# A change to a kernel

A Trainium2 kernel in raw Bass. Each change is traced through the code before it is run; then its result is given, and at the end why.

## The inputs

From the reference program:

~~~python
D_MODEL = 1024
BATCH = 1
SEQ = 256
DEPTH = 1
NSA_HEADS = 8
NSA_KV_GROUPS = 2
NSA_HPG = NSA_HEADS // NSA_KV_GROUPS
NSA_HEAD_DIM = 64
CMP_LEN = 32
CMP_STRIDE = 16
CMP_HIDDEN = 256
SEL_BLOCK = 64
SEL_TOP_N = 16
N_LOCAL_SEL = 2
WINDOW = 512
Q_BLOCK = 128
RET_HEADS = 4
RET_QK_DIM = 128
RET_V_DIM = 256
RET_CHUNK = 128
ROPE_BASE = 10000.0
REL_BUCKETS = 32
REL_MAX_DIST = 128
N_GROUPS = 4
EXPERTS_PER_GROUP = 8
N_EXPERTS = N_GROUPS * EXPERTS_PER_GROUP
EXPERT_TOP_K = 2
EXPERT_FF = 256
EPS = 1e-6
NSA_Q_W = NSA_HEADS * NSA_HEAD_DIM
NSA_KV_W = NSA_KV_GROUPS * NSA_HEAD_DIM
RET_QK_W = RET_HEADS * RET_QK_DIM
RET_V_W = RET_HEADS * RET_V_DIM
SPLITS = (NSA_Q_W, 6 * NSA_KV_W, 3 * NSA_HEADS, RET_QK_W, RET_QK_W, RET_V_W, RET_V_W, D_MODEL, D_MODEL)
IN_PROJ_W = NSA_Q_W + 6 * NSA_KV_W + 3 * NSA_HEADS + 2 * RET_QK_W + 2 * RET_V_W + 2 * D_MODEL
kernel_name = 'hybrid_nsa_retention_hmoe_block'
_drawn_inputs = setup_inputs
def setup_inputs(seed: int = 0) -> dict:
    key = jax.random.key(seed)
    ks = jax.random.split(key, 24)
    f32 = jnp.float32
    def nrm(k, shape, scale):
        return jax.random.normal(k, shape, f32) * scale
    D = D_MODEL
    return {
        'x': nrm(ks[0], (BATCH, SEQ, D), 1.0),
        'rel_bias': nrm(ks[1], (REL_BUCKETS, NSA_HEADS), 0.5),
        'norm_mix': 1.0 + nrm(ks[2], (DEPTH, D), 0.01),
        'w_in': nrm(ks[3], (DEPTH, D, IN_PROJ_W), D ** -0.5),
        'cmp_pos_k': nrm(ks[4], (DEPTH, CMP_LEN, NSA_HEAD_DIM), 0.1),
        'cmp_k_w1': nrm(ks[5], (DEPTH, CMP_LEN * NSA_HEAD_DIM, CMP_HIDDEN), (CMP_LEN * NSA_HEAD_DIM) ** -0.5),
        'cmp_k_w2': nrm(ks[6], (DEPTH, CMP_HIDDEN, NSA_HEAD_DIM), CMP_HIDDEN ** -0.5),
        'cmp_pos_v': nrm(ks[7], (DEPTH, CMP_LEN, NSA_HEAD_DIM), 0.1),
        'cmp_v_w1': nrm(ks[8], (DEPTH, CMP_LEN * NSA_HEAD_DIM, CMP_HIDDEN), (CMP_LEN * NSA_HEAD_DIM) ** -0.5),
        'cmp_v_w2': nrm(ks[9], (DEPTH, CMP_HIDDEN, NSA_HEAD_DIM), CMP_HIDDEN ** -0.5),
        'ret_norm': 1.0 + nrm(ks[10], (DEPTH, RET_V_W), 0.01),
        'w_nsa_up': nrm(ks[11], (DEPTH, NSA_Q_W, D), NSA_Q_W ** -0.5),
        'w_ret_up': nrm(ks[12], (DEPTH, RET_V_W, D), RET_V_W ** -0.5),
        'w_out': nrm(ks[13], (DEPTH, D, D), D ** -0.5),
        'norm_ffn': 1.0 + nrm(ks[14], (DEPTH, D), 0.01),
        'w_router_group': nrm(ks[15], (DEPTH, D, N_GROUPS), D ** -0.5),
        'b_router_group': nrm(ks[16], (DEPTH, N_GROUPS), 0.01),
        'w_router_expert': nrm(ks[17], (DEPTH, D, N_EXPERTS), D ** -0.5),
        'b_router_expert': nrm(ks[18], (DEPTH, N_EXPERTS), 0.01),
        'moe_w_gate': nrm(ks[19], (DEPTH, N_EXPERTS, D, EXPERT_FF), D ** -0.5),
        'moe_w_up': nrm(ks[20], (DEPTH, N_EXPERTS, D, EXPERT_FF), D ** -0.5),
        'moe_w_down': nrm(ks[21], (DEPTH, N_EXPERTS, EXPERT_FF, D), EXPERT_FF ** -0.5),
        'norm_final': 1.0 + nrm(ks[22], (D,), 0.01),
    }
def setup_inputs(seed=0):
    import zlib
    import numpy as np
    out = dict(_drawn_inputs(seed))
    spreads = {}
    factors = {'norm_mix': 3.205,
     'cmp_pos_k': 23.311,
     'ret_norm': 37.26,
     'b_router_group': 40.152,
     'b_router_expert': 32.336,
     'norm_final': 180.055,
     'cmp_pos_v': 63.527,
     'norm_ffn': 8.0}
    for name, (base, spread) in spreads.items():
        noise = np.random.default_rng([zlib.crc32(name.encode()), seed]).standard_normal(out[name].shape)
        drawn = base * np.exp(spread * noise) if base else spread * noise
        out[name] = jnp.asarray(drawn.astype(out[name].dtype))
    for name, factor in factors.items():
        out[name] = (out[name] * factor).astype(out[name].dtype)
    return out
~~~

## The kernel

This version passes the check below. Parts that the changes do not touch are left out, as marked.

~~~python
from contextlib import ExitStack
import numpy as np
import concourse.bass as bass
from concourse import mybir
F32 = mybir.dt.float32
U32 = mybir.dt.uint32
ALU = mybir.AluOpType
ACT = mybir.ActivationFunctionType
AX = mybir.AxisListType.X
P = 128
D, S = 1024, 256
KT = D // P
TT = S // P
# ... lines 14 to 21 left out
EPS = 1e-6
# ... lines 23 to 40 left out
def shape_tables():
    def onehot(dist):
        t = np.zeros((BUCKETS + 1, dist.size), np.float32)
# ... lines 44 to 72 left out
C_ROT = C_IO + NE
# ... lines 74 to 91 left out
GATHER_N, DOWN_C = ["G0.n", "G1.n"], ["O0.c", "O1.c"]
SEG = dict(first=GATHER_N, body=BATCH_C + GATHER_N + DOWN_C, last=BATCH_C + DOWN_C)
SEG_BANK0 = dict(first=len(BATCH_C) % 4, body=0, last=0)
SEG_N = {s: [sum((i + SEG_BANK0[s]) % 4 == b for i in range(len(js))) for b in range(4)] for s, js in SEG.items()}
ROUND_N = [SEG_N["first"][b] + (NB - 1) * SEG_N["body"][b] + SEG_N["last"][b] for b in range(4)]
NBANK = 8
# ... lines 98 to 105 left out
def build(nc, a, out):
    with ExitStack() as ctx:
        def sb(name, shape, dt=F32):
            return ctx.enter_context(nc.sbuf_tensor(name, shape, dt))
        def sem(name):
            return ctx.enter_context(nc.semaphore(name))
        bank = [ctx.enter_context(nc.psum_tensor(f"bank{i}", [P, 512], F32)) for i in range(NBANK)]
        full = [sem(f"full{i}") for i in range(NBANK)]
        emptied = [sem(f"emptied{i}") for i in range(NBANK)]
        def ps(job):
            return bank[PLACE[job][0]]
# ... lines 117 to 122 left out
        ring = sb("ring", [P, NSLOT * SLOT])
        x = sb("x", [P, TT, D])
        xs = sb("xs", [P, TT, D])
        def region(name, n=2048):
            return sb(name, [P, n])
        pair_a = region("hT_and_y", 4096)
        pair_b = region("vr_and_gr", 4096)
        r_kpad, r_qkT, r_X = region("keys"), region("qkT"), region("windows")
        hT = pair_a[:, 0:2048].rearrange("p (k t) -> p k t", k=KT)
        y = pair_a[:, 2048:4096].rearrange("p (t d) -> p t d", t=TT)
        vr = pair_b[:, 0:2048].rearrange("p (t d) -> p t d", t=TT)
        gr = pair_b[:, 2048:4096].rearrange("p (t d) -> p t d", t=TT)
        cst = sb("cst", [P, C_END])
        buckets = sb("buckets", [BUCKETS + 1, S + P])
        relb = sb("relb", [BUCKETS + 1, HEADS])
        vecs = sb("vecs", [NVEC, P])
        vecT = sb("vecT_sb", [P, NVEC])
        etab = sb("etab", [HEADS, 384])
        Tb = sb("Tb", [P, HEADS * S])
# ... lines 142 to 155 left out
        nsa = sb("nsa", [P, 6144])
# ... lines 157 to 160 left out
        hpart = sb("hidden_partial", [P, 2, CMP_HID])
        hid = sb("hid", [P, 128])
        hid2 = sb("hid2", [P, 128])
        hidv = sb("hidv", [P, 2, P])
        Kc = sb("Kc", [P, GROUPS, 2, NC16])
        Vc = small(HEADS, HD)
        Pc = small(TT, HEADS, NC16)
        PcT = small(S)
        sg = sb("sg", [P, TT, 24])
        st = sb("st", [P, 256])
        mneg = sb("mneg", [P, TT, HEADS, 2])
        mx = sb("mx", [P, TT, HEADS, 2])
        sums = sb("sums", [P, TT, HEADS, 2])
        coef = sb("coef", [P, TT, HEADS, 2])
        wr = sb("wr", [P, KT, NG + NE])
        rbias = sb("rbias", [P, NG + NE])
        comb = sb("comb", [P, TT, NE])
# ... lines 178 to 184 stand in the diff
        ri = sb("ri", [P, TT, 16], U32)
        nffn = yaT[:, :, :].rearrange("p a t -> p (a t)")
        nf = cst[:, C_ROT:C_ROT + D]
        rtmp = yaT[:, 0:2, :].rearrange("p a t -> p (a t)")
        bdram = nc.dram_tensor("bias_rows", (HEADS, 384), F32, kind="Internal").ap()
        ident = cst[:, C_ID:C_ID + P]
        flip = cst[:, C_J:C_J + P]
        maskc = cst[:, C_MC:C_MC + TT * NC16].rearrange("p (t c) -> p t c", t=TT)
        headmask = cst[:, C_HM:C_HM + HEADS]
        tri = cst[:, C_TRI:C_TRI + P]
# ... lines 195 to 203 left out
        PT = nsa[:, 3072:6144].rearrange("p (h b n) -> p h b n", h=4, b=2)
        gate = nsa[:, 0:2 * KT * S].rearrange("p (w k t) -> p w k t", w=2, k=KT)
        m0 = nsa[:, 0:4096]
        selG = m0[:, 0:256].rearrange("p (t e s) -> p t e s", t=TT, e=BE)
        selW = m0[:, 256:512].rearrange("p (t e s) -> p t e s", t=TT, e=BE)
        selWT = m0[:, 512:768]
        hg = m0[:, 768:1792].rearrange("p (k s) -> p k s", k=KT)
        gu_sb = m0[:, 1792:2816].rearrange("p (b n) -> p b n", b=2)
        o_sb = m0[:, 2816:3840].rearrange("p (h n) -> p h n", h=2)
        m1 = cst[:, C_ROT + D:C_ROT + D + 512].rearrange("p (a j f s) -> p a j f s", a=2, j=BE, f=2)
# ... lines 214 to 219 stand in the diff
            ("transposers_loaded", "cst_loaded", "bias_row_of_ones", "vecs_loaded", "tables_loaded", "small_loaded", "router_loaded", "nf_loaded"))
        s_x = [sem(f"x_loaded{t}") for t in range(TT)]
        s_plg = sem("pool_gelu_chain")
        s_slot = [sem(f"slot_loaded{i}") for i in range(NSLOT)]
        s_U = [sem(f"bias_rows_loaded{h}") for h in range(HEADS)]
        s_brow, s_out = sem("bias_rows_stored"), sem("out_stored")
        s_ms = sem("memsets_done")
        s_dv = sem("vector_chain")
        s_ac = sem("scalar_chain")
        s_xs = sem("xs_ready")
        s_rs, s_rstd = sem("variance_ready"), sem("rstd_ready")
        s_neg, s_exp, s_prob = sem("negmax_ready"), sem("exp_done"), sem("prob_ready")
        s_garg, s_th, s_hid = sem("gelu_arg"), sem("gelu_tanh"), sem("hidden_ready")
        s_Xb = sem("cmp_blocks_ready")
        s_cm, s_ce, s_pc = sem("cmp_max"), sem("cmp_exp"), sem("cmp_prob_ready")
        s_sg, s_gt = sem("branch_gates_tanh"), sem("swish_tanh")
        s_y = sem("ret_y_ready")
        s_mrg = sem("merged_ready")
        s_rm, s_re = sem("router_args"), sem("router_exps")
        s_gu = [sem(f"gate_up_loaded{j}") for j in range(BE)]
        s_dw = [[sem(f"down_half{h}_loaded{j}") for h in range(2)] for j in range(BE)]
        s_gu_res = [sem(f"resident_gate_up_loaded{j}") for j in range(NRES)]
        s_dw_res = [sem(f"resident_down_loaded{j}") for j in range(BE)]
        s_out1, s_out0_used = sem("out1_loaded"), sem("out0_used")
        s_sq, s_xn, s_xr, s_w = sem("squares_summed"), sem("x_normed"), sem("expert_input_done"), sem("selection_weights_ready")
        s_wr = sem("router_weights_scaled")
        s_nffn, s_nr = sem("ffn_norm_loaded"), sem("rounds_ready")
# ... lines 247 to 254 stand in the diff
            i = BLOCKS.index(block)
            return ring[:, (i % NSLOT) * SLOT:(i % NSLOT + 1) * SLOT]
        def loaded(block):
            if block == "out1":
                return s_out1, 16
            i = BLOCKS.index(block)
            return s_slot[i % NSLOT], 16 * (i // NSLOT + 1) + (16 * (PARTS0 - 1) if i % NSLOT == 0 else 0)
        def cols(block, n):
            return slot(block)[:, 0:KT * n].rearrange("p (k n) -> p k n", k=KT)
        w_in = a["w_in"][0].rearrange("(k p) n -> p k n", p=P)
# ... lines 265 to 279 left out
        GU = [b.rearrange("p (k w f) -> p k w f", k=KT, w=2) for b in (pair_a[:, :], slots[0], slots[1], slots[3])]
# ... lines 281 to 284 left out
        def place(seg, job, r, b=0):
            i = SEG[seg].index(job)
            k = (i + SEG_BANK0[seg]) % 4
            base = LAST_N[k] + i // 4
            if seg != "first":
                base += SEG_N["first"][k]
            if seg == "last":
                base += (NB - 1) * SEG_N["body"][k]
            return k, r * ROUND_N[k] + b * SEG_N["body"][k] + base
        def step_full(*at):
            k, n = place(*at)
            return full[k], n + 1
        def step_out(*at):
            k, n = place(*at)
            return emptied[k], n + 1
        def rounds(eng, body):
            body(0)
            eng.wait_ge(s_nr, 1)
            left = eng.value_load(nround_i[0:1, 0:1], min_val=1, max_val=ROUNDS)
            with eng.If(left > 1):
                with eng.Fori(1, ROUNDS) as r:
                    with eng.If(r < left):
                        body(r)
        block = ctx.enter_context(nc.Block())
        @block.sync
        def _(sp):
            for t in range(TT):
                sp.dma_start(x[:, t, :], a["x"][0, t * P:(t + 1) * P, :]).then_inc(s_x[t], 16)
            sp.dma_start(cst[:, 0:C_MC], a["packed"][:, 0:C_MC]).then_inc(s_cst, 16)
            def load(bi):
                b = BLOCKS[bi]
                if bi >= NSLOT:
                    sp.wait_ge(*is_full(LAST_USE[BLOCKS[bi - NSLOT]]))
                src, n = SRC[b]
                dst = cols(b, n) if n else slot(b).rearrange("p (k n) -> p k n", k=src.shape[1])
                sp.dma_start(dst, src).then_inc(loaded(b)[0], 16)
            for i in range(PARTS0):
                ks = slice(i * KT // PARTS0, (i + 1) * KT // PARTS0)
                sp.dma_start(cols("kv0", 512)[:, ks, :], SRC["kv0"][0][:, ks, :]).then_inc(s_slot[0], 16)
            load(1)
            sp.dma_start(cst[:, C_MC:C_END], a["packed"][:, C_MC:C_END]).then_inc(s_cst2, 16)
            load(2)
            load(3)
            sp.wait_ge(*is_emptied("btab"))
            sp.dma_start(bdram, etab[:, :]).then_inc(s_brow, 16)
            sp.wait_ge(s_brow, 16)
            for h in range(HEADS):
                src = bass.AP(bdram.tensor, h * 384, [[1, P], [1, S]])
                sp.dma_start(U[:, h * S:(h + 1) * S], src).then_inc(s_U[h], 16)
# ... lines 334 to 336 left out
            def load_gu(j, e):
                sp.dma_start(GU[j].rearrange("p k w f -> p (k w f)"), expert(gate_up_v, j, e)).then_inc(s_gu[j], 16)
            def load_dw(js, e):
                for h in range(2):
                    for j in js:
                        sp.dma_start(DW[j][:, h, :, :].rearrange("p k n -> p (k n)"),
                                     expert(down_v[:, h, :, :], j, e)).then_inc(s_dw[j][h], 16)
            def load_dw_res(j):
                sp.dma_start(DW_res[j].rearrange("p h k n -> p h (k n)"),
# ... lines 346 to 349 left out
            sp.wait_ge(*is_full("Y11"))
            load_dw((2, 3), 0)
            load_dw_res(0)
            sp.wait_ge(*is_full("PV3"))
            load_dw_res(3)
            load(BLOCKS.index("out0"))
            sp.wait_ge(s_y, TT)
            sp.dma_start(slot("out1").rearrange("p (k n) -> p k n", k=4), SRC["out1"][0]).then_inc(s_out1, 16)
            def vec(dst, src, s):
                sp.dma_start(dst, src.rearrange("(a n) -> a n", a=1).broadcast_to((P, D))).then_inc(s, 16)
            sp.wait_ge(*is_full("yrT3"))
            load_gu(0, 0)
            sp.wait_ge(*is_full("up7"))
            vec(nffn, a["norm_ffn"][0], s_nffn)
            vec(nf, a["norm_final"], s_nf)
            for j in range(1, BE):
                load_gu(j, 0)
            for j in range(NRES):
                if j == 0:
                    sp.wait_ge(s_out0_used, 1)
                else:
                    sp.wait_ge(*is_full("out3"))
                sp.dma_start(GU_res[j].rearrange("p k w f -> p (k w f)"), gate_up_v[BE + j]).then_inc(s_gu_res[j], 16)
            sp.wait_ge(s_seed, 1)
            sp.wait_ge(s_xn, TT)
            load_dw_res(1)
            sp.wait_ge(s_xr, TT)
# ... lines 377 to 383 stand in the diff
                def behind(b, job):
                    sp.wait_ge(*step_full("body", job, r, b))
                behind(0, "GU0.c")
                load_gu(0, 2 * BE)
                for j in range(NRES, BE):
                    behind(0, f"GU{j}.c")
                    load_gu(j, BE)
                behind(0, "O1.c")
                for j in range(1, NRES):
                    load_gu(j, 2 * BE)
                load_dw(range(BE), 2 * BE)
                for j in range(NRES, BE):
                    behind(1, f"GU{j}.c")
                    load_gu(j, 2 * BE)
                with sp.Fori(2, NB - 1) as b:
                    for j in range(BE):
                        behind(b, f"GU{j}.c")
                        load_gu(j, b * BE + BE)
# ... lines 402 to 415 stand in the diff
            pool.wait_ge(s_ms, 1)
            def rstd(n, col):
                pool.wait_ge(s_rs, n)
                pool.tensor_tensor(st[:, col + 32:col + 34], st[:, col:col + 2],
                                   st[:, 250:251].broadcast_to((P, 2)), ALU.pow).then_inc(s_rstd, 1)
            pool.memset(relb[:, :], 1.0).then_inc(s_relone, 1)
            rstd(1, 0)
            pool.memset(Kpad[:, :], 0.0)
            pool.memset(X[:, :, :, :], 0.0)
            pool.memset(Xb[:, :, :, :, :], 0.0)
# ... lines 426 to 432 stand in the diff
            pool.dma_start(wr[:, :, 0:NG], a["w_router_group"][0].rearrange("(k p) g -> p k g", p=P)).then_inc(s_rw, 16)
            pool.dma_start(wr[:, :, NG:NG + NE], a["w_router_expert"][0].rearrange("(k p) g -> p k g", p=P)).then_inc(s_rw, 16)
            pool.dma_start(rbias[:, 0:NG], a["b_router_group"].broadcast_to((P, NG))).then_inc(s_rw, 16)
            pool.dma_start(rbias[:, NG:NG + NE], a["b_router_expert"].broadcast_to((P, NE))).then_inc(s_rw, 16)
            pool.wait_ge(*is_emptied("kvcT"))
            pool.wait_ge(*is_emptied("vecT"))
            for i in range(2):
                for g in range(GROUPS):
                    win = X[:, i, g, :].rearrange("p (c u two) -> p u c two", u=8, two=2)
                    for hi in range(2):
                        ins = pool.tensor_tensor(Xb[:, i, 8 * hi:8 * hi + 8, g, 0:NCMP], win[:, :, hi:hi + NCMP, 0],
                                                 vecT[:, 24 + 16 * i + 8 * hi:32 + 16 * i + 8 * hi].unsqueeze(2).broadcast_to((P, 8, NCMP)), ALU.add)
            ins.then_inc(s_Xb, 1)
            k = [0]
            def link(ins):
                k[0] += 1
                ins.then_inc(s_plg, 1)
                pool.wait_ge(s_plg, k[0])
# ... lines 451 to 453 left out
            link(pool.tensor_scalar(hid2[:, :], hid2[:, :], 0.044715, 1.0, ALU.mult, ALU.add))
            pool.tensor_tensor(hid2[:, :], hid2[:, :], hid[:, :], ALU.mult).then_inc(s_garg, 1)
            pool.wait_ge(s_th, 1)
            link(pool.tensor_scalar(hid2[:, :], hid2[:, :], 1.0, 1.0, ALU.mult, ALU.add))
# ... lines 458 to 460 left out
                    c0 = 64 + n * 32 + g * 16
                    ins = pool.tensor_copy(hidv[:, n, g * 64:(g + 1) * 64].rearrange("p (h c) -> p h c", h=4),
                                           hid2[:, c0:c0 + 16].unsqueeze(1).broadcast_to((P, 4, 16)))
            ins.then_inc(s_hid, 1)
            for i in range(4):
                rstd(2 + i, 8 + 4 * i)
            for t in range(TT):
                pool.wait_ge(s_rs, 6 + t)
                pool.tensor_tensor(st[:, 36 + t:37 + t], st[:, 4 + t:5 + t], st[:, 250:251], ALU.pow).then_inc(s_rstd, 1)
            pool.wait_ge(s_nffn, 16)
# ... lines 471 to 482 stand in the diff
                b, n = PLACE[job]
                if n > 0:
                    pe.wait_ge(emptied[b], n)
                return bank[b]
            def done(job, ins):
                ins.then_inc(full[PLACE[job][0]], 1)
            def have(*jobs):
                for j in jobs:
                    pe.wait_ge(*is_emptied(j))
            def mm(o, l, r, s, e):
# ... lines 493 to 730 left out
            def add(q, l, r, s, e, w=512):
                return nc.tensor.matmul(bank[4 + q][:, 0:w], l, r, start=s, stop=e, skip_group_check=True)
            def seed(q):
                return add(q, ident, x[:, q // 2, (q % 2) * 512:(q % 2 + 1) * 512], True, False)
            for q in range(4):
                ins = seed(q)
            ins.then_inc(s_seed, 1)
            o = begin("pos")
            pe.wait_ge(s_M, TT)
# ... lines 740 to 745 left out
            def steps(seg, r, b, weights):
                def start(job):
                    k, n = place(seg, job, r, b)
                    pe.wait_ge(emptied[k], n)
                    return bank[k]
                def end(job, ins):
                    ins.then_inc(full[place(seg, job, r, b)[0]], 1)
                def out(job):
                    pe.wait_ge(*step_out(seg, job, r, b))
                def gather(n):
                    pe.wait_ge(s_sel, n * TT + TT)
                    for h in range(2):
                        o = start(f"G{h}.n")
                        for k in range(4):
                            for t in range(TT):
                                ins = mm(o[:, k * P:(k + 1) * P], xe[:, t, (4 * h + k) * P:(4 * h + k + 1) * P],
# ... lines 762 to 769 left out
                def gate_up(j):
# ... lines 771 to 773 left out
                    for kk in range(2):
                        if j == 0:
                            pe.wait_ge(*step_out("body", f"G{kk}.n", r, (NB - 1 if seg == "last" else b) - 1))
# ... lines 777 to 785 left out
                        ins = mm(o[:, q * C:(q + 1) * C], gu_sb[:, j % 2, q * P:(q + 1) * P], fold, True, True)
                    end(f"T{j}.c", ins)
                def down(h):
                    for j in range(BE):
                        pe.wait_ge(*weights[j][3][h])
                    o = start(f"O{h}.c")
                    for f in range(2):
                        for j in range(BE):
                            ins = mm(o[j * C:(j + 1) * C, :], hide[:, j, f, :],
                                     weights[j][1][:, h, f, :], f == 0, f == 1)
                    end(f"O{h}.c", ins)
# ... lines 797 to 803 stand in the diff
                    return
                gate_up(0)
                gate_up(1)
                turn(0)
                gate_up(2)
                turn(1)
                gate_up(3)
                turn(2)
                turn(3)
                weight_transposes(n)
                if seg == "body":
                    gather(n + 1)
# ... lines 816 to 824 stand in the diff
                    second = isinstance(b, int) and b == 1
                    ws = []
                    for j in range(BE):
                        def count(resident):
                            skipped = 1 if resident and not (isinstance(b, int) and b == 0) else 0
                            return (r * (NB - 1) if resident else r * NB) + (b - skipped) + 1
                        gu = (GU[j], (s_gu[j], count(j < NRES) * 16))
                        dw = (DW[j], [(s_dw[j][h], count(True) * 16) for h in range(2)])
                        if second and j < NRES:
                            gu = (GU_res[j], (s_gu_res[j], 16))
                        if second:
                            dw = (DW_res[j], [(s_dw_res[j], 16)] * 2)
                        ws.append((gu[0], dw[0], gu[1], dw[1]))
                    return ws
                steps("first", r, 0, None)
                for b in range(2):
                    steps("body", r, b, weights(b))
                with pe.Fori(2, NB - 1) as b:
# ... lines 843 to 851 stand in the diff
                act.wait_ge(*is_full(job))
                return ps(job)
            def freed(job, ins):
                ins.then_inc(emptied[PLACE[job][0]], 1)
            def norm_cols(pre, i, c0):
                o = take(f"{pre}{i}")
                act.wait_ge(*is_emptied("vecT"))
                for j in range(2):
                    k = 2 * i + j
                    ins = nc.scalar.activation(hT[:, k, :], o[:, j * S:(j + 1) * S], ACT.Copy, scale=vecT[:, c0 + k:c0 + k + 1])
                freed(f"{pre}{i}", ins)
            def copy(job, dst, src, scale=1.0):
                freed(job, nc.scalar.activation(dst, src, ACT.Copy, scale=scale))
# ... lines 865 to 884 left out
            nc.scalar.activation(sg[:, :, :], vwin[:, :, P:P + 24], ACT.Tanh, scale=0.5).then_inc(s_sg, 1)
# ... lines 886 to 891 left out
            def exps(h):
                act.wait_ge(s_neg, h + 1)
                for t in range(TT):
                    for b in range(2):
                        p = prob[:, h % 4, b, t * P:(2 * t + 1) * P] if t == 0 else prob[:, h % 4, b, P:384]
                        ins = nc.scalar.activation(p, p, ACT.Exp, bias=mneg[:, t, h, b:b + 1],
                                                   accum_out=sums[:, t, h, b:b + 1])
# ... lines 899 to 905 left out
            def swish(t, n):
                o = take(f"gr{n}{t}")
                nc.scalar.activation(gr[:, t, n * 512:(n + 1) * 512], o[:, :], ACT.Tanh, scale=0.5).then_inc(s_gt, 1)
# ... lines 909 to 928 left out
            nc.scalar.activation(hid2[:, :], hid2[:, :], ACT.Tanh, scale=0.7978845608028654).then_inc(s_th, 1)
# ... lines 930 to 934 left out
            for g in range(GROUPS):
                for r in range(2):
                    nc.scalar.activation(Kc[r * HD:(r + 1) * HD, g, r, :], o[r * HD:(r + 1) * HD, g * 16:(g + 1) * 16],
                                         ACT.Copy, scale=0.5).then_inc(s_ac, 1)
# ... lines 939 to 966 left out
            def merge_gate(w, i):
                j = f"g{'ab'[w]}{i}"
                o = take(j)
                freed(j, nc.scalar.activation(gate[:, w, 2 * i:2 * i + 2, :], o[:, :].rearrange("p (a t) -> p a t", a=2),
                                              ACT.Tanh, scale=0.5))
# ... lines 972 to 979 left out
            def squares(t, n):
                act.wait_ge(*is_emptied(f"out{2 * t + n}"))
                nc.scalar.activation(xe[:, t, n * 512:(n + 1) * 512], x[:, t, n * 512:(n + 1) * 512], ACT.Square,
                                     accum_out=st[:, 204 + 2 * t + n:205 + 2 * t + n]).then_inc(s_sq, 1)
            def normed(t):
                act.wait_ge(s_rstd, 6 + t)
                nc.scalar.activation(xe[:, t, :], x[:, t, :], ACT.Copy, scale=st[:, 36 + t:37 + t]).then_inc(s_xn, 1)
            def exps_router(t):
                act.wait_ge(s_rm, 2 * t + 1)
                nc.scalar.activation(rt[:, t, 110:114], rt[:, t, 40:44], ACT.Exp, bias=rt[:, t, 108:109],
                                     accum_out=rt[:, t, 109:110]).then_inc(s_re, 1)
# ... lines 991 to 1004 left out
            def steps(seg, r, b):
                def out_of(job, dst, src=slice(0, 512)):
                    k, _ = place(seg, job, r, b)
                    act.wait_ge(*step_full(seg, job, r, b))
                    nc.scalar.activation(dst, bank[k][:, src], ACT.Copy).then_inc(emptied[k], 1)
                def gathered():
                    out_of("G0.n", hg[:, 0:4, :].rearrange("p k s -> p (k s)"))
                def tanh(j):
                    job = f"T{j}.c"
                    act.wait_ge(*step_full(seg, job, r, b))
                    nc.scalar.activation(th_sb[:, j, :, :].rearrange("p f s -> p (f s)"), bank[place(seg, job, r, b)[0]][:, 0:2 * C],
                                         ACT.Tanh, scale=0.5).then_inc(s_tanh, 1)
                if seg == "first":
                    gathered()
                    return
                out_of("GU1.c", gu_sb[:, 1, :])
                tanh(0)
                tanh(1)
                out_of("GU3.c", gu_sb[:, 1, :])
                tanh(2)
                tanh(3)
                out_of("WT.c", selWT[:, :], slice(0, S))
# ... lines 1027 to 1032 stand in the diff
                    steps("body", r, b)
# ... lines 1034 to 1046 stand in the diff
            def link(ins):
                chain[0] += 1
                ins.then_inc(s_dv, 1)
                dve.wait_ge(s_dv, chain[0])
            V = nc.vector
            def take(job):
                dve.wait_ge(*is_full(job))
                return ps(job)
            def freed(job, ins):
                ins.then_inc(emptied[PLACE[job][0]], 1)
            def tsc(o, i, s1, s2, op0, op1):
                return V.tensor_scalar(o, i, s1, s2, op0, op1)
            def norm_cols(pre, i, c0):
                o = take(f"{pre}{i}")
                dve.wait_ge(*is_emptied("vecT"))
                for j in range(2):
                    k = 2 * i + j
                    ins = tsc(hT[:, k, :], o[:, j * S:(j + 1) * S], vecT[:, c0 + k:c0 + k + 1], None, ALU.mult, ALU.bypass)
                freed(f"{pre}{i}", ins)
            for t in range(TT):
                dve.wait_ge(s_x[t], 16)
                ins = V.tensor_tensor_reduce(xs[:, t, :], x[:, t, :], x[:, t, :], 1.0, 0.0, ALU.mult, ALU.add,
                                             st[:, 200 + t:201 + t])
            link(ins)
            tsc(st[:, 0:2], st[:, 200:202], 1.0 / D, EPS, ALU.mult, ALU.add).then_inc(s_rs, 1)
            dve.wait_ge(s_rstd, 1)
            for t in range(TT):
                tsc(xs[:, t, :], x[:, t, :], st[:, 32 + t:33 + t], None, ALU.mult, ALU.bypass).then_inc(s_xs, 1)
# ... lines 1075 to 1090 left out
            link(tsc(sg[:, :, :], sg[:, :, :], 1.0, 0.5, ALU.add, ALU.mult))
            dve.wait_ge(*is_full("xT3"))
            def rotate(nm, s, t):
# ... lines 1094 to 1100 left out
                freed(f"{nm}r{t}", V.tensor_tensor(q, q, tmp, ALU.add))
                dve.wait_ge(*is_emptied(f"{nm}r{t}"))
            def biased(h):
# ... lines 1104 to 1108 left out
                for t in range(TT):
# ... lines 1110 to 1112 left out
                    for b in range(2):
                        dst = prob[:, h % 4, b, 0:P] if t == 0 else prob[:, h % 4, b, P:384]
                        ins = V.tensor_tensor_reduce(dst, o[:, b * S:b * S + w], Tt[:, h, S - w:S], 1.0, -3e38, ALU.add, ALU.max,
# ... lines 1116 to 1119 left out
                tsc(mneg[:, :, h, :], mx[:, :, h, :], -1.0, None, ALU.mult, ALU.bypass).then_inc(s_neg, 1)
            def scaled(h):
# ... lines 1122 to 1125 left out
                for b in range(2):
                    for t in range(TT):
                        p = prob[:, h % 4, b, 0:P] if t == 0 else prob[:, h % 4, b, P:384]
                        ins = tsc(p, p, coef[:, t, h, b:b + 1], None, ALU.mult, ALU.bypass)
# ... lines 1130 to 1151 left out
            m16, s16 = st[:, 64:80], st[:, 80:96]
            def over_blocks(v):
                return v.unsqueeze(2).broadcast_to((P, TT * HEADS, NC16))
            for t in range(TT):
                j0 = (TT - 1 - t) * P + CMP_LEN - 1
                n = min(NCMP, (S - 1 - j0) // CMP_STRIDE + 1)
                ins = V.tensor_tensor(Pc[:, t, :, 0:n], o[:, t * P:(t + 1) * P].rearrange("p (h c) -> p h c", c=NC16)[:, :, 0:n],
                                      Tt[:, :, j0:j0 + (n - 1) * CMP_STRIDE + 1:CMP_STRIDE], ALU.add)
# ... lines 1160 to 1168 left out
            link(V.tensor_reduce(s16, p3, AX, ALU.add))
            link(tsc(s16, s16, 1e-30, None, ALU.max, ALU.bypass))
# ... lines 1171 to 1176 left out
            def swish(t, n):
# ... lines 1178 to 1181 left out
                freed(f"gr{n}{t}", V.scalar_tensor_tensor(g, g, 1.0, o[:, :], ALU.add, ALU.mult))
# ... lines 1183 to 1194 left out
            for i, (t, hp) in enumerate(((0, 0), (0, 1), (1, 0), (1, 1))):
                o = take(f"Y{t}{hp}")
                for j in range(2):
                    ins = V.bn_stats(st[:, 100 + 6 * j:106 + 6 * j], o[:, j * RV:(j + 1) * RV])
                link(ins)
                for j in range(2):
                    ins = V.bn_aggr(st[:, 120 + 2 * j:122 + 2 * j], st[:, 100 + 6 * j:106 + 6 * j])
                link(ins)
                tsc(st[:, 8 + 4 * i:10 + 4 * i], st[:, 120:124].rearrange("p (a b) -> p b a", b=2)[:, 1, :], EPS, None,
                    ALU.add, ALU.bypass).then_inc(s_rs, 1)
                dve.wait_ge(s_rstd, 2 + i)
# ... lines 1206 to 1208 left out
                for j in range(2):
                    ins = tsc(y[:, t, (2 * hp + j) * RV:(2 * hp + j + 1) * RV], o[:, j * RV:(j + 1) * RV],
                              st[:, 120 + 2 * j:121 + 2 * j], st[:, 40 + 4 * i + j:41 + 4 * i + j], ALU.subtract, ALU.mult)
# ... lines 1212 to 1219 left out
            for i in range(4):
                o = take(f"yrT{i}")
                for j in range(2):
                    k = 2 * i + j
                    ins = tsc(yrT[:, k, :], o[:, j * S:(j + 1) * S], vecT[:, 16 + k:17 + k], 0.5, ALU.mult, ALU.mult)
                freed(f"yrT{i}", ins)
            for i in range(KT):
# ... lines 1227 to 1230 left out
                V.scalar_tensor_tensor(gate[:, 0, i, :], gate[:, 0, i, :], 1.0, o[:, 0:S], ALU.add, ALU.mult)
                freed(f"up{i}", V.scalar_tensor_tensor(gate[:, 1, i, :], gate[:, 1, i, :], 1.0, o[:, S:2 * S], ALU.add, ALU.mult))
                dve.wait_ge(*is_emptied(f"up{i}"))
                V.tensor_tensor(gate[:, 0, i, :], gate[:, 0, i, :], gate[:, 1, i, :], ALU.add).then_inc(s_mrg, 1)
            dve.wait_ge(s_rw, 64)
            V.tensor_tensor(wr[:, :, :], wr[:, :, :], vecT[:, KT:2 * KT].unsqueeze(2).broadcast_to((P, KT, NG + NE)), ALU.mult).then_inc(s_wr, 1)
            def residual(t, n):
                o = take(f"out{2 * t + n}")
                xx = x[:, t, n * 512:(n + 1) * 512]
                freed(f"out{2 * t + n}", V.scalar_tensor_tensor(xx, o[:, :], 0.5, xx, ALU.mult, ALU.add))
            def variance(t):
                dve.wait_ge(s_sq, 2 * t + 2)
                link(V.tensor_tensor(st[:, 200 + t:201 + t], st[:, 204 + 2 * t:205 + 2 * t], st[:, 205 + 2 * t:206 + 2 * t], ALU.add))
                tsc(st[:, 4 + t:5 + t], st[:, 200 + t:201 + t], 1.0 / D, EPS, ALU.mult, ALU.add).then_inc(s_rs, 1)
# ... lines 1245 to 1247 left out
            def router(t):
                le = rt[:, t, 4:36].rearrange("p (g e) -> p g e", g=NG)
                masked = rt[:, t, 64:96].rearrange("p (g e) -> p g e", g=NG)
                dve.wait_ge(s_rstd, 6 + t)
                o = take(f"route{t}")
                link(V.scalar_tensor_tensor(rt[:, t, 40:44], o[:, 0:NG], st[:, 36 + t:37 + t], rbias[:, 0:NG], ALU.mult, ALU.add))
                freed(f"route{t}", V.scalar_tensor_tensor(rt[:, t, 4:36], o[:, NG:NG + NE], st[:, 36 + t:37 + t],
                                                          rbias[:, NG:NG + NE], ALU.mult, ALU.add))
                link(V.max(rt[:, t, 48:56], rt[:, t, 40:48]))
                tsc(rt[:, t, 108:109], rt[:, t, 48:49], -1.0, None, ALU.mult, ALU.bypass).then_inc(s_rm, 1)
                link(V.max_index(ri[:, t, 0:8], rt[:, t, 48:56], rt[:, t, 40:48]))
                link(V.tensor_copy(rt[:, t, 104:105], ri[:, t, 0:1]))
                link(tsc(rt[:, t, 60:64], iota[:, 0:NG], rt[:, t, 104:105], NEG, ALU.not_equal, ALU.mult))
                dve.wait_ge(*is_emptied(f"route{t}"))
                link(V.tensor_tensor(masked, le, rt[:, t, 60:64].unsqueeze(2).broadcast_to((P, NG, EPG)), ALU.add))
# ... lines 1263 to 1266 left out
                tsc(comb1[:, t, :], iota, rt[:, t, 104:105], None, ALU.is_equal, ALU.bypass)
                link(tsc(rt[:, t, 124:156], iota, rt[:, t, 105:106], None, ALU.is_equal, ALU.bypass))
                V.tensor_tensor(comb1[:, t, :], comb1[:, t, :], rt[:, t, 124:156], ALU.add).then_inc(s_M, 1)
# ... lines 1270 to 1280 left out
            dve.wait_ge(s_M, TT)
            link(tsc(posm[:, :, :], comb1[:, :, :], -1.0, 1e9, ALU.add, ALU.mult))
            o = take("pos")
            V.tensor_reduce(nround[:, 0:1], o[:, 2 * NE:3 * NE], AX, ALU.max)
            V.tensor_tensor(posm[:, :, :], o[:, 0:2 * NE].rearrange("p (t e) -> p t e", t=TT),
                            posm[:, :, :], ALU.add).then_inc(emptied[PLACE["pos"][0]], 1)
            dve.wait_ge(*is_emptied("pos"))
            def routing_weights():
                link(tsc(nround[:, 8:16], iota[:, 0:ROUNDS], -float(C), nround[:, 0:1], ALU.mult, ALU.add))
                link(tsc(nround[:, 8:16], nround[:, 8:16], 0.0, None, ALU.is_gt, ALU.bypass))
                link(V.tensor_reduce(nround[:, 1:2], nround[:, 8:16], AX, ALU.add))
                V.tensor_copy(nround_i[:, :], nround[:, 1:2]).then_inc(s_nr, 1)
                dve.wait_ge(s_re, 4)
                link(tsc(rt[:, :, 107:108], rt[:, :, 106:107], 1.0, None, ALU.add, ALU.bypass))
                link(V.tensor_tensor(rt[:, :, 107:108], rt[:, :, 107:108], rt[:, :, 109:110], ALU.mult))
                link(V.reciprocal(rt[:, :, 107:108], rt[:, :, 107:108]))
                link(tsc(rt[:, :, 120:121], rt[:, :, 107:108], 0.5, None, ALU.mult, ALU.bypass))
                link(V.tensor_tensor(rt[:, :, 121:122], rt[:, :, 120:121], rt[:, :, 106:107], ALU.mult))
                for t in range(TT):
                    ins = tsc(comb[:, t, :], iota, rt[:, t, 104:105], rt[:, t, 120:121], ALU.is_equal, ALU.mult)
                    ins = tsc(rt[:, t, 124:156], iota, rt[:, t, 105:106], rt[:, t, 121:122], ALU.is_equal, ALU.mult)
                link(ins)
                link(V.tensor_tensor(comb[:, :, :], comb[:, :, :], rt[:, :, 124:156], ALU.add))
            def steps(seg, r, b):
                n = r * NB + b
                def out_of(job, dst, src=slice(0, 512)):
                    k, _ = place(seg, job, r, b if seg == "body" else 0)
                    dve.wait_ge(*step_full(seg, job, r, b if seg == "body" else 0))
                    V.tensor_copy(dst, bank[k][:, src]).then_inc(emptied[k], 1)
                def gathered():
                    out_of("G1.n", hg[:, 4:8, :].rearrange("p k s -> p (k s)"))
                def hidden(j):
                    dve.wait_ge(s_tanh, n * BE + j + 1)
                    k, _ = place(seg, f"T{j}.c", r, 0)
                    h, t = (v[:, j, :, :].rearrange("p f s -> p (f s)") for v in (hide, th_sb))
                    V.scalar_tensor_tensor(h, t, 1.0, bank[k][:, 0:2 * C], ALU.add, ALU.mult).then_inc(s_hch, 1)
                    dve.wait_ge(s_hch, n * BE + j + 1)
                    V.tensor_tensor(h, h, bank[k][:, 2 * C:4 * C], ALU.mult).then_inc(emptied[k], 1)
# ... lines 1319 to 1329 left out
                if seg == "first":
                    if not isinstance(r, int):
                        V.tensor_scalar(posm[:, :, :], posm[:, :, :], -float(C), None, ALU.add, ALU.bypass).then_inc(s_shift, 1)
                        dve.wait_ge(s_shift, r)
                    select(0)
                    if isinstance(r, int):
                        routing_weights()
                    select_weights(n, 0)
                    gathered()
                    return
                out_of("GU0.c", gu_sb[:, 0, :])
                hidden(0)
                if seg == "body":
                    select(b + 1)
                out_of("GU2.c", gu_sb[:, 0, :])
                hidden(1)
                hidden(2)
                hidden(3)
                if seg == "body":
# ... lines 1349 to 1355 stand in the diff
                    steps("body", r, b)
# ... lines 1357 to 1375 stand in the diff
def expert_rows(gate, up, down):
    def by_row(w):
        return w[0].reshape(NE, KT, P, FF).transpose(0, 2, 1, 3)
    gate_up = np.stack([by_row(gate), by_row(up)], 3).reshape(NE, P, 2 * KT * FF)
    halves = down[0].reshape(NE, FF // P, P, 2, D // 2).transpose(0, 3, 2, 1, 4).reshape(NE, 2, P, D)
    return dict(moe_gate_up=gate_up, moe_down=halves)
def kernel(**inputs):
    import concourse.bacc as bacc
    from concourse.bass_utils import run_bass_kernel_spmd
    nc = bacc.Bacc("TRN2", target_bir_lowering=False, num_devices=1)
    arrays, aps = {}, {}
# ... lines 1387 to 1392 left out
    out = nc.dram_tensor("out_0", (1, S, D), F32, kind="ExternalOutput").ap()
# ... lines 1394 to 1396 left out
~~~

## The check

Each version is built for the chip and then run in the instruction-level simulator with its race detector on. The run must end, and the outputs must be finite and agree with the reference within bounds. A version can fail by a data race, a semaphore race, a deadlock, NaN or inf, wrong values, a read of memory that it has not written, or a refusal by the build. The simulator fills memory that was never written with NaN and refuses most reads of bytes that still belong to an earlier tile. The race detector takes semaphore waits and drains, with what follows from them, as order. Queue order serves between TensorE's matmuls and transposes, except in the row-tile case below; on another engine it does not order a compute instruction's write after an earlier compute instruction's read, whatever the distance. It also counts as data races, when nothing orders them, two engines on one PSUM bank and 32-partition quadrant, reads included; two matmuls from different row tiles of one tiling mode into one bank and quadrant; and two Pool instructions in which different Q7 cores both read or both write the same 16 partitions, the cores being counted from each operand's start partition. A wait on an engine's compute instruction covers its earlier compute instructions. Most reads of SBUF or PSUM bytes last written under another tensor's name are refused, padding included.

## Change 1, to the kernel above

~~~diff
--- before.py
+++ after.py
@@ -178,7 +178,6 @@
         comb1 = sb("member", [P, TT, NE])
         ones = sb("ones", [P, P])
         posm = sb("posm", [P, TT, NE])
-        zeros = sb("zeros", [P, P])
         nround = sb("nround", [P, 16])
         nround_i = sb("nround_i", [P, 1], mybir.dt.int32)
         rt = sb("rt", [P, TT, 160])
@@ -214,6 +213,8 @@
         hide, th_sb = m1[:, 0], m1[:, 1]
         h2T = nsa[:, 2048:4096].rearrange("p (k t) -> p k t", k=KT)
         xe = Tb[:, :].rearrange("p (t d) -> p t d", t=TT)
+        final = pair_a[:, 0:2048].rearrange("p (t d) -> p t d", t=TT)
+        squared = pair_a[:, 2048:4096].rearrange("p (t d) -> p t d", t=TT)
         U = y[:, :, :].rearrange("p t d -> p (t d)")
         qkr = xs[:, :, :].rearrange("p t (s d) -> p t s d", s=2)
         s_cst, s_cst2, s_relone, s_vec, s_tab, s_small, s_rw, s_nf = (sem(n) for n in
@@ -247,8 +248,11 @@
         s_sel, s_tanh = sem("selection_ready"), sem("expert_tanh")
         s_shift = sem("slots_shifted")
         s_hch = sem("expert_vector_chain")
-        s_M, s_seed, s_sum, s_fsq = sem("membership_ready"), sem("sums_seeded"), sem("sums_complete"), sem("final_squares")
-        s_fin, s_fq, s_flast = sem("final_ready"), sem("last_quarter_scaled"), sem("last_quarter_ready")
+        s_M, s_seed = sem("membership_ready"), sem("sums_seeded")
+        s_sum = [sem(f"sums_half{h}") for h in range(2)]
+        s_fsq = [sem(f"final_squares_half{h}") for h in range(2)]
+        s_xnf = [sem(f"final_weighted_half{h}") for h in range(2)]
+        s_fin, s_fq = sem("final_ready"), sem("third_quarter_ready")
         def slot(block):
             if block == "out1":
                 return pair_b[:, :]
@@ -377,7 +381,7 @@
             load_dw_res(2)
             def one_round(r):
                 if not isinstance(r, int):
-                    sp.wait_ge(*step_full("last", "O1.c", r - 1))
+                    sp.wait_ge(*step_out("last", "O1.c", r - 1))
                     for j in range(BE):
                         load_gu(j, 0)
                     load_dw(range(BE), 0)
@@ -402,14 +406,15 @@
                     behind(b, "O1.c")
                     load_dw(range(BE), b * BE + BE)
             rounds(sp, one_round)
-            for t in range(TT):
-                for n in range(2):
-                    if 2 * t + n < 3:
-                        sp.wait_ge(s_fin, 2 * t + n + 1)
-                    else:
-                        sp.wait_ge(s_flast, 1)
-                    sp.dma_start(out[0, t * P:(t + 1) * P, n * 512:(n + 1) * 512], xe[:, t, n * 512:(n + 1) * 512]).then_inc(s_out, 16)
-            sp.wait_ge(s_out, 64)
+            def store(t, w):
+                sp.dma_start(out[0, t * P:(t + 1) * P, w], final[:, t, w]).then_inc(s_out, 16)
+            sp.wait_ge(s_fin, 1)
+            store(0, slice(0, D))
+            sp.wait_ge(s_fq, 1)
+            store(1, slice(0, 512))
+            sp.wait_ge(s_fin, 2)
+            store(1, slice(512, D))
+            sp.wait_ge(s_out, 48)
         @block.gpsimd
         def _(pool):
             pool.memset(st[:, 250:251], -0.5).then_inc(s_ms, 1)
@@ -426,7 +431,6 @@
             pool.memset(Kc[:, :, :, :], 0.0)
             pool.memset(rt[:, :, :], -3e38)
             pool.memset(Pc[:, :, :, :], NEG)
-            pool.memset(zeros[:, :], 0.0)
             pool.memset(ones[:, :], 1.0).then_inc(s_ms, 1)
             for i, nm in enumerate(("cmp_k_w2", "cmp_v_w2")):
                 pool.dma_start(w2[:, i, :, :], a[nm][0].rearrange("(k p) d -> p k d", p=P)).then_inc(s_small, 16)
@@ -471,12 +475,7 @@
             for t in range(TT):
                 pool.wait_ge(s_xn, t + 1)
                 pool.tensor_tensor(xe[:, t, :], xe[:, t, :], nffn, ALU.mult).then_inc(s_xr, 1)
-            for t in range(TT):
-                pool.wait_ge(s_rs, 8 + t)
-                pool.tensor_tensor(st[:, 38 + t:39 + t], st[:, 6 + t:7 + t], st[:, 250:251], ALU.pow).then_inc(s_rstd, 1)
-            pool.wait_ge(s_nf, 16)
-            pool.wait_ge(s_fq, 1)
-            pool.tensor_tensor(xe[:, 1, 512:D], xe[:, 1, 512:D], nf[:, 512:D], ALU.mult).then_inc(s_flast, 1)
+            rstd(8, 6)
         @block.tensor
         def _(pe):
             def begin(job):
@@ -797,7 +796,9 @@
                 def combine(h):
                     out(f"O{h}.c")
                     for t in range(TT):
-                        ins = add(2 * t + h, selWT[:, t * P:(t + 1) * P], o_sb[:, h, :], False, False)
+                        ins = add(2 * t + h, selWT[:, t * P:(t + 1) * P], o_sb[:, h, :], False, seg == "last")
+                        if seg == "last":
+                            ins.then_inc(s_sum[h], 1)
                 n = r * NB + (NB - 1 if seg == "last" else b)
                 if seg == "first":
                     gather(n)
@@ -816,9 +817,12 @@
                 for j in range(BE):
                     out(f"T{j}.c")
                 down(0)
-                down(1)
+                if seg == "body":
+                    down(1)
                 out("WT.c")
                 combine(0)
+                if seg == "last":
+                    down(1)
                 combine(1)
             def one_round(r):
                 def weights(b):
@@ -843,9 +847,6 @@
                     steps("body", r, b, weights(b))
                 steps("last", r, 0, weights(NB - 1))
             rounds(pe, one_round)
-            for q in range(4):
-                ins = add(q, zeros[:, :], zeros[:, 0:1], False, True, 1)
-            ins.then_inc(s_sum, 1)
         @block.scalar
         def _(act):
             def take(job):
@@ -1027,6 +1028,11 @@
                 if seg == "body":
                     gathered()
                 out_of("O0.c", o_sb[:, 0, :])
+            def final_squares(h, n):
+                for t in range(TT):
+                    act.wait_ge(s_sum[h], n + t + 1)
+                    nc.scalar.activation(squared[:, t, h * 512:(h + 1) * 512], bank[4 + 2 * t + h][:, :], ACT.Square, scale=D ** -0.5,
+                                         accum_out=st[:, 210 + 2 * h + t:211 + 2 * h + t]).then_inc(s_fsq[h], 1)
             def one_round(r):
                 steps("first", r, 0)
                 for b in range(2):
@@ -1034,13 +1040,15 @@
                 with act.Fori(2, NB - 1) as b:
                     steps("body", r, b)
                 steps("last", r, 0)
+                final_squares(0, r * TT)
+                if not isinstance(r, int):
+                    act.wait_ge(s_sum[1], r * TT + TT)
             rounds(act, one_round)
-            act.wait_ge(s_sum, 1)
-            for q in range(3):
-                nc.scalar.activation(m0[:, 512 * (q + 1):512 * (q + 2)], bank[4 + q][:, :], ACT.Square,
-                                     accum_out=st[:, 210 + q:211 + q]).then_inc(s_fsq, 1)
-            act.wait_ge(s_rstd, 9)
-            nc.scalar.activation(xe[:, 1, 512:D], bank[7][:, :], ACT.Copy, scale=st[:, 39:40]).then_inc(s_fq, 1)
+            final_squares(1, 0)
+            for h in range(2):
+                act.wait_ge(s_xnf[h], TT)
+            act.wait_ge(s_rstd, 8)
+            nc.scalar.activation(final[:, 1, 0:512], final[:, 1, 0:512], ACT.Copy, scale=st[:, 39:40]).then_inc(s_fq, 1)
         @block.vector
         def _(dve):
             chain = [0]
@@ -1349,7 +1357,15 @@
                     dve.wait_ge(*step_full(seg, "WT.c", r, b))
                     select_weights(n + 1, b + 1)
                     gathered()
+                else:
+                    weighted(0, r * TT)
                 out_of("O1.c", o_sb[:, 1, :])
+            def weighted(h, n):
+                dve.wait_ge(s_nf, 16)
+                w = slice(h * 512, (h + 1) * 512)
+                for t in range(TT):
+                    dve.wait_ge(s_sum[h], n + t + 1)
+                    V.tensor_tensor(final[:, t, w], bank[4 + 2 * t + h][:, :], nf[:, w], ALU.mult).then_inc(s_xnf[h], 1)
             def one_round(r):
                 steps("first", r, 0)
                 for b in range(2):
@@ -1357,19 +1373,20 @@
                 with dve.Fori(2, NB - 1) as b:
                     steps("body", r, b)
                 steps("last", r, NB - 1)
+                if not isinstance(r, int):
+                    dve.wait_ge(s_xnf[0], r * TT + TT)
+                    dve.wait_ge(s_fsq[0], r * TT + TT)
+                    dve.wait_ge(s_sum[1], r * TT + TT)
             rounds(dve, one_round)
-            dve.wait_ge(s_sum, 1)
-            link(V.tensor_copy(m0[:, 2048:2560], bank[7][:, :]))
-            link(V.tensor_tensor_reduce(m0[:, 2560:3072], m0[:, 2048:2560], m0[:, 2048:2560], 1.0, 0.0, ALU.mult, ALU.add, st[:, 213:214]))
-            for t in range(TT):
-                dve.wait_ge(s_fsq, 2 + t)
-                link(V.tensor_tensor(st[:, 202 + t:203 + t], st[:, 210 + 2 * t:211 + 2 * t], st[:, 211 + 2 * t:212 + 2 * t], ALU.add))
-                tsc(st[:, 6 + t:7 + t], st[:, 202 + t:203 + t], 1.0 / D, EPS, ALU.mult, ALU.add).then_inc(s_rs, 1)
-            dve.wait_ge(s_nf, 16)
-            for q in range(3):
-                t, w = q // 2, slice((q % 2) * 512, (q % 2 + 1) * 512)
-                dve.wait_ge(s_rstd, 8 + t)
-                V.scalar_tensor_tensor(xe[:, t, w], bank[4 + q][:, :], st[:, 38 + t:39 + t], nf[:, w], ALU.mult, ALU.mult).then_inc(s_fin, 1)
+            weighted(1, 0)
+            for h in range(2):
+                dve.wait_ge(s_fsq[h], TT)
+            V.scalar_tensor_tensor(st[:, 6:8], st[:, 210:212], EPS, st[:, 212:214], ALU.add, ALU.add).then_inc(s_rs, 1)
+            for h in range(2):
+                dve.wait_ge(s_xnf[h], TT)
+            dve.wait_ge(s_rstd, 8)
+            tsc(final[:, 0, :], final[:, 0, :], st[:, 38:39], None, ALU.mult, ALU.bypass).then_inc(s_fin, 1)
+            tsc(final[:, 1, 512:D], final[:, 1, 512:D], st[:, 39:40], None, ALU.mult, ALU.bypass).then_inc(s_fin, 1)
 _INS = ["x", "rel_bias", "norm_mix", "w_in", "cmp_pos_k", "cmp_k_w1", "cmp_k_w2", "cmp_pos_v", "cmp_v_w1", "cmp_v_w2",
         "ret_norm", "w_nsa_up", "w_ret_up", "w_out", "norm_ffn", "w_router_group", "b_router_group",
         "w_router_expert", "b_router_expert", "norm_final"]
~~~

### Trace

1. The hunks, in order.
- `zeros` is removed.
- New views: `final` on pair_a[:, 0:2048] and `squared` on pair_a[:, 2048:4096].
- `s_sum`, `s_fsq` and `s_xnf` become pairs by half. `s_flast` goes.
- SP's round start waits `step_out` of O1.c instead of `step_full`.
- The stores now come from `final`: three DMAs, 48 counts.
- The Pool memset of `zeros` goes, and the last Pool work becomes `rstd(8, 6)`.
- PE: `combine` increments `s_sum[h]` per t in the last segment, with stop set. `down(1)` moves after `combine(0)` there. The closing zero matmuls go.
- ACT: `final_squares(h, n)` reads banks 4+2t+h and writes `squared` and st 210..213.
- DVE: `weighted(h, n)` reads banks 4+2t+h and writes `final`. The tail is rewritten.

2. Removed names. `zeros` was read by the closing matmuls, which go too, and no printed use remains. `s_flast` had one increment (Pool) and one wait (SP), and both are gone. The `s_ms` increment stays on the `ones` memset. Left-out lines could name either, but none printed does.

3. Counts on `s_rs` and `s_rstd`. `s_rs` gets 1 from the first norm, 4 from the Y loop and 2 from `variance`, so 7, and the new `scalar_tensor_tensor` makes 8. `rstd(8, 6)` waits 8, reads st 6:8 and writes st 38:40. Pool's increments on `s_rstd` are 1 + 4 + 2 + 1 = 8, and both engines wait 8. The counts agree.

4. Does the variance keep its value? Square is taken with scale D ** -0.5, so each accumulator is a sum of x²/D over 512 columns. Columns are 210 + 2h + t: h=0 gives 210 and 211, h=1 gives 212 and 213. `(st[210:212] + EPS) + st[212:214]` gives one value per t, and pow -0.5 follows. This is right. The four columns have one writer each, and DVE waits `s_fsq[h]` at TT for both h.

5. PE order in the last segment: `down(0)`, `out("WT.c")`, `combine(0)`, `down(1)`, `combine(1)`. `combine(0)` waits for O0.c to be emptied. ACT does that after WT.c, without needing O1. DVE runs `weighted(0, 0)`, which waits `s_sum[0]` at 1 and 2, both from `combine(0)`. Then DVE drains O1.c, which `down(1)` filled, and `combine(1)` follows. SP's `s_nf` was loaded long before. No cycle is seen. O0.c still precedes O1.c in DOWN_C, so the job-to-bank counts stand.

6. Who holds pair_a when `final` is written? GU[0] is all of pair_a, read by PE in `gate_up(0)` of the last batch. `weighted(0)` waits `s_sum[0]`, incremented by a later PE matmul, which covers those reads. `squared` has the same cover on ACT. SP's last load into GU[0] was consumed by that gate_up. In a single round the writes are ordered.

7. The two new readers of the accumulator banks. In round 0, h=0, t=0:
- ACT: `act.wait_ge(s_sum[h], n + t + 1)` is `s_sum[0]` >= 1, then Square of `bank[4 + 2 * t + h]`, bank 4, all 128 partitions.
- DVE: `dve.wait_ge(s_sum[h], n + t + 1)` is `s_sum[0]` >= 1, then `V.tensor_tensor(final[:, t, w], bank[4 + 2 * t + h][:, :], ...)`, bank 4, all 128 partitions.

Is one ordered behind the other? ACT's preceding work is `out_of("O0.c")`, and its wait on `s_xnf` comes after every square. DVE waits `s_nf` and `s_sum[0]` before the read. Its first wait on `s_fsq[0]` comes after `weighted(1, 0)`, or at the end of a later round. O1.c's drain comes after DVE's read and reaches only PE.
Thus nothing orders the two reads of bank 4, and both are released by the same increment. For t=1 both take bank 6 on `s_sum[0]` >= 2.

8. Could the other half be better? `final_squares(1, 0)` and `weighted(1, 0)` both wait `s_sum[1]` >= 1, then 2, and read banks 5 and 7. ACT may trail, since it finishes half 0 first, but no semaphore makes DVE's order follow from it. DVE's waits on `s_fsq` come after both of its reads. The same conflict holds.

9. Are two reads harmless? The Trainium skill's page "PSUM — Partial Sum Buffer" says that a ScalarE read with a VectorE read on one bank and quadrant raises PSUM_COLLISION and mostly returns wrong data. The check also counts reads by two engines on one bank and quadrant. The old code avoided this: ACT squared banks 4 to 6 while DVE took bank 7, and later reads waited on `s_fsq` through `s_rs` and `s_rstd`.

10. Later rounds. SP's `load_gu(0, 0)` overwrites pair_a after DVE empties O1.c. That covers `final` half 0, but not ACT's write of `squared`, which only `s_fsq[0]` marks. In a round r >= 1 this DMA may overlap ACT's Square output. The number of rounds depends on the largest expert load. With 512 assignments over 32 experts the mean is 16. C is not printed, but four C-row blocks in 128 partitions suggest up to 32, so one round is likely. This fault is possible, yet secondary.

11. The tail. `final[:, 1, 0:512]` is rescaled in place by ACT after `s_xnf` at TT for both halves, and `final[:, 0, :]` and the last quarter by DVE after `s_xnf` and `s_rstd`. The regions are disjoint. SP stores t=0 after `s_fin` 1, the third quarter after `s_fq` 1 and the last after `s_fin` 2, with 3 × 16 = 48 waited. `nf` is the cst view, written by SP's DMA under the same tensor. These places hold.

12. Weighing. The arithmetic, counts and progress hold. The certain fault is on PSUM banks 4 and 6, then 5 and 7: ScalarE's Square and VectorE's multiply read one bank after the same `s_sum` increment with no order between them. It is met in the first round whatever the inputs. The pair_a overwrite would need a second round. The forecast is a data race reported on a shared PSUM bank.

Verdict before the run: it fails with a data race (chance of passing: 4 in 100).

### Result

The version failed with a data race.

~~~text
PsumBankConflict: PSUM bank conflict (core 0): Activation READ(bank4) and the earlier DVE READ(bank4) both use PSUM bank 4, partitions 0-31, and nothing orders them: the earlier instruction is DVE instruction #432 and engine Activation is only synchronized with DVE instructions through #431.
Prior Instruction I-3898 : DVE TensorTensor wait:S[sums_half0]>=1 out=[dt.float32@hT_and_y_set:[[4096, 128], [1, 512]]] in=[dt.float32@bank4_set:[[512, 128], [1, 512]], dt.float32@cst_set+328:[[2024, 128], [1, 512]]] op=AluOpType.mult  update:S[final_weighted_half0]++1
Current Instruction I-3034 : ACT Activation wait:S[sums_half0]>=1 out=[dt.float32@hT_and_y_set+2048:[[4096, 128], [1, 512]], dt.float32@st_set+210:[[256, 128], [1, 1]]] in=[dt.float32@bank4_set:[[512, 128], [1, 512]], 0, 0.03125, 0] func=ActivationFunctionType.Square  update:S[final_squares_half0]++1
~~~

## Trying a fix

Step 7 found it: Activation's Square (I-3034) and DVE's TensorTensor (I-3898) both read bank4 on `sums_half0` >= 1, unordered. `weighted` must wait on ACT's matching square through `s_fsq[h]`. One line serves every t and h, and also cures step 10's `squared` overwrite.

~~~diff
--- before.py
+++ after.py
@@ -1365,5 +1365,5 @@
                 w = slice(h * 512, (h + 1) * 512)
                 for t in range(TT):
-                    dve.wait_ge(s_sum[h], n + t + 1)
+                    dve.wait_ge(s_fsq[h], n + t + 1)
                     V.tensor_tensor(final[:, t, w], bank[4 + 2 * t + h][:, :], nf[:, w], ALU.mult).then_inc(s_xnf[h], 1)
             def one_round(r):
~~~

Each square already waits for its completed sum, so DVE's new wait implies the old one and places its read behind ACT's. `s_fsq[0]` gains TT per round, matching n = r * TT; half 1 is counted once. ACT reaches its half-0 squares without O1.c's drain, so no cycle appears. That drain now also follows the writes of `squared`. The remaining risk is a later fault in the rewritten tail or left-out lines, hidden until now. Chance of passing: 87 in 100.

The patched version passed the check.

The run confirms that waiting for each square removes the reported conflict and exposes no other fault in this check; the patched version was not run on a chip. The patch cures the fault. It gives up the overlap of the two reads of one bank, and VectorE's drain of O1.c now also waits for both half-0 squares. The square for t=1 may still run beside the multiply for t=0. The cure of step 10's later-round overwrite follows from the printed lines, but no result shows that a second round ran.

## Why change 1 failed

The deciding rule is that two engines may not use one PSUM bank and quadrant unordered, reads included. It stands in the check's text and in the Trainium skill's page on PSUM. Before the change, VectorE's reads of banks 4 to 6 waited on `s_rstd`, which followed `s_fsq`.

A chip would likely be harmed when the two reads overlap: wrong data and status 1004. Not run on a chip.

The trace in hindsight. Step 7 decided it, and the message names its pair. The counts of step 3 (`s_rs` 8, `s_rstd` 8) and of step 11 (48) recompute. One clause of step 7 is false: O1.c's drain does not reach only PE, since change 1 makes SP wait `step_out("last", "O1.c", r - 1)`, as steps 1 and 10 say. That wait does not order ScalarE's square against VectorE's read of bank 4, so the verdict stands.

The conflicts on banks 6, 5 and 7 in steps 7 and 8 follow from the same lines, but the message reports only bank 4. Step 10's second fault, `load_gu(0, 0)` over `squared` in a later round, is not settled by the message. The patched version lacks it, since VectorE waits `s_fsq[0]` before it drains O1.c, which SP awaits. Its "one round is likely" rests on an unprinted C and is a guess.

To carry over. When a change lets ScalarE and VectorE both consume a PSUM result straight from the matmul's semaphore, check that one of them waits for the other's read of that bank and quadrant, since two reads collide too.
